# A change to a kernel

A Trainium2 kernel in raw Bass. Each change is traced through the code before it is run; then its result is given, and at the end why.

## The inputs

From the reference program:

~~~python
D_MODEL = 1024
BATCH = 1
SEQ = 1024
DEPTH = 1
DEC_BATCH = 8
DEC_SEQ = 1
PAST_LEN = 1024
PAGE_SIZE = 128
NSA_HEADS = 8
NSA_KV_HEADS = 2
HEAD_DIM = 64
NSA_GROUP = NSA_HEADS // NSA_KV_HEADS
NSA_WIDTH = NSA_HEADS * HEAD_DIM
KV_WIDTH = NSA_KV_HEADS * HEAD_DIM
CMP_BLOCK = 32
SLC_BLOCK = 64
SLC_TOPN = 16
WINDOW = 512
QUERY_BLOCK = 128
ATTN_SCALE = HEAD_DIM ** -0.5
RET_HEADS = 8
RET_KDIM = 64
RET_VDIM = 64
RET_WIDTH = RET_HEADS * RET_VDIM
RET_CHUNK = 128
ROPE_BASE = 10000.0
REL_BUCKETS = 32
REL_MAX_DIST = 1024
EPS = 1e-6
MIX_WIDTH = NSA_WIDTH + RET_WIDTH
SPLIT_WIDTHS = (NSA_WIDTH, KV_WIDTH, KV_WIDTH, KV_WIDTH, KV_WIDTH, KV_WIDTH, KV_WIDTH,
                3 * NSA_HEADS, NSA_WIDTH, RET_HEADS * RET_KDIM, RET_HEADS * RET_KDIM, RET_WIDTH, RET_WIDTH)
IN_WIDTH = sum(SPLIT_WIDTHS)
SPLIT_POINTS = tuple(int(v) for v in np.cumsum(SPLIT_WIDTHS)[:-1])
kernel_name = 'hybrid_nsa_retention_step'
_drawn_inputs = setup_inputs
def setup_inputs(seed: int = 0) -> dict:
    key = jax.random.key(seed)
    ks = jax.random.split(key, 24)
    n_pages = PAST_LEN // PAGE_SIZE
    n_phys = (DEC_BATCH * n_pages * 5) // 4
    win_buf = min(WINDOW, PAST_LEN)
    nrm = lambda k, shape, scale: jax.random.normal(k, shape, jnp.float32) * scale
    pool = (n_phys, PAGE_SIZE, NSA_KV_HEADS, HEAD_DIM)
    flat_in = CMP_BLOCK * HEAD_DIM
    return {
        'x_prompt': nrm(ks[0], (BATCH, SEQ, D_MODEL), 1.0),
        'x_sample': nrm(ks[1], (DEC_BATCH, DEC_SEQ, D_MODEL), 1.0),
        'cache_cmp_k': nrm(ks[2], pool, 1.0),
        'cache_cmp_v': nrm(ks[3], pool, 1.0),
        'cache_slc_k': nrm(ks[4], pool, 1.0),
        'cache_slc_v': nrm(ks[5], pool, 1.0),
        'cache_win_k': nrm(ks[6], (DEC_BATCH, win_buf, NSA_KV_HEADS, HEAD_DIM), 1.0),
        'cache_win_v': nrm(ks[7], (DEC_BATCH, win_buf, NSA_KV_HEADS, HEAD_DIM), 1.0),
        'state_ret': nrm(ks[8], (DEC_BATCH, RET_HEADS, RET_KDIM, RET_VDIM), 1.0),
        'page_table': jax.random.permutation(ks[9], n_phys)[:DEC_BATCH * n_pages].reshape(DEC_BATCH, n_pages).astype(jnp.int32),
        'norm_g': 1.0 + nrm(ks[10], (D_MODEL,), 0.02),
        'w_in': nrm(ks[11], (D_MODEL, IN_WIDTH), D_MODEL ** -0.5),
        'q_norm_g': 1.0 + nrm(ks[12], (HEAD_DIM,), 0.02),
        'k_norm_g': 1.0 + nrm(ks[13], (HEAD_DIM,), 0.02),
        'cmp_pe_k': nrm(ks[14], (CMP_BLOCK, HEAD_DIM), 0.1),
        'cmp_w1_k': nrm(ks[15], (flat_in, HEAD_DIM), flat_in ** -0.5),
        'cmp_w2_k': nrm(ks[16], (HEAD_DIM, HEAD_DIM), HEAD_DIM ** -0.5),
        'cmp_pe_v': nrm(ks[17], (CMP_BLOCK, HEAD_DIM), 0.1),
        'cmp_w1_v': nrm(ks[18], (flat_in, HEAD_DIM), flat_in ** -0.5),
        'cmp_w2_v': nrm(ks[19], (HEAD_DIM, HEAD_DIM), HEAD_DIM ** -0.5),
        'rel_bias': nrm(ks[20], (REL_BUCKETS, NSA_HEADS), 0.5),
        'ret_gn_g': 1.0 + nrm(ks[21], (RET_WIDTH,), 0.02),
        'w_out': nrm(ks[22], (MIX_WIDTH, D_MODEL), MIX_WIDTH ** -0.5),
    }
def setup_inputs(seed=0):
    import zlib
    import numpy as np
    out = dict(_drawn_inputs(seed))
    spreads = {}
    factors = {'cache_slc_k': 6.616,
     'cache_slc_v': 5.36,
     'q_norm_g': 8.0,
     'k_norm_g': 2.808,
     'cmp_pe_k': 8.0,
     'cmp_pe_v': 6.726,
     'rel_bias': 2.704,
     'ret_gn_g': 7.542}
    for name, (base, spread) in spreads.items():
        noise = np.random.default_rng([zlib.crc32(name.encode()), seed]).standard_normal(out[name].shape)
        drawn = base * np.exp(spread * noise) if base else spread * noise
        out[name] = jnp.asarray(drawn.astype(out[name].dtype))
    for name, factor in factors.items():
        out[name] = (out[name] * factor).astype(out[name].dtype)
    return out
~~~

## The kernel

This version passes the check below. Parts that the changes do not touch are left out, as marked.

~~~python
import math
from contextlib import ExitStack
import numpy as np
import concourse.bass as bass
from concourse import mybir
from concourse.alu_op_type import AluOpType as ALU
ACT = mybir.ActivationFunctionType
AX = mybir.AxisListType.X
F32 = mybir.dt.float32
F32R = mybir.dt.float32r
I32 = mybir.dt.int32
P = 128
D = 1024
T = 1024
TT = T // P
NT = TT + 1
B = 8
ROWS = T + B
KT = D // P
H, HKV, G, HD = 8, 2, 4, 64
# ... lines 21 to 27 left out
C_Q, C_KV, C_WG, C_ZN, C_QR, C_KR, C_VR, C_ZR = 0, 512, 1024, 1304, 1816, 2328, 2840, 3352
GROUPS = [("qr", C_QR, 512), ("kr", C_KR, 512), ("vr", C_VR, 512), ("zr", C_ZR, 512),
          ("q", C_Q, 512), ("wg", C_WG, 280), ("kv", C_KV, 512), ("zn", C_ZN, 512)]
KIND = [g[0] for g in GROUPS]
NG = len(GROUPS)
CB = 32
NBP = T // CB
NBS = B * NBP
L_FULL, L_SLC, L_SWIN, L_SCMP = T + P, T, WIN, NBP
O_FULL, O_SLC = 0, L_FULL
L_SKEW = P * (L_FULL + 1) + T
# ... lines 39 to 43 left out
L_TABLE = O_BLK + 35 * CB
N_HOT = -(-L_TABLE // 512)
# ... lines 46 to 49 left out
def rows_of(t):
    return P if t < TT else B
def view(ap, *dims):
    return bass.AP(ap.tensor, ap.offset, [list(ap.ap[0])] + [list(d) for d in dims])
# ... lines 54 to 66 left out
class Memory:
    def __init__(self, nc, at):
        self.nc, self.at = nc, at
    def put(self, name, shape, dtype=F32):
        size = (4 * int(np.prod(shape[1:])) + 31) // 32 * 32
        tensor = self.nc.alloc_sbuf_tensor_at(name, list(shape), dtype, offset=self.at)
        self.at += size
        return tensor
class Shared:
    def __init__(self, nc):
        self.nc, self.semaphores = nc, []
    def semaphore(self, name):
        self.semaphores.append(self.nc.alloc_semaphore(name=name))
# ... lines 80 to 85 left out
def layout(nc, s):
    m = Memory(nc, 16512)
    s.ident = m.put("ident", [P, P])
# ... lines 89 to 95 left out
    s.kh = m.put("k_high", [P, 2, HKV, T], F32R)
    s.k_region = 16512 + 3 * 1024
    s.kl = m.put("k_low", [P, 2, HKV, T], F32R)
    s.v_region = m.at
    s.v = m.put("v_nat", [P, 2, TT, KVW])
    s.rq_region = m.at
    s.qs = m.put("q_stack", [P, H, T], F32R)
    m.at = s.rq_region
# ... lines 104 to 106 left out
    s.kct = m.put("kct", [P, 2, T])
# ... lines 108 to 111 left out
    s.wraw = m.put("w_raw", [P, KT, 512])
    s.wh = m.put("w_high", [P, KT, 512], F32R)
    s.wl = m.put("w_low", [P, KT, 512], F32R)
    s.st_region = m.at
# ... lines 116 to 121 stand in the diff
    s.kgain = tail.put("k_gain", [P, HD])
    s.pet = tail.put("pe_t", [P, 2, CB])
    s.raw_a = Memory(nc, s.w_region).put("raw_pages_a", [P, FIRST, PAGES, P])
    s.c_first = [nc.alloc_semaphore(name=f"c_first{u}") for u in range(FIRST)]
def stores_of(kind, t):
    if kind == "zr" or kind == "zn":
# ... lines 128 to 131 left out
def project(nc, s, io):
    m = Memory(nc, s.k_region)
    rope = m.put("rope", [P, 2, NT, HD])
    rot = m.put("rotated", [P, 2, 512])
    first = Memory(nc, m.at)
# ... lines 137 to 139 left out
    assert first.at <= s.rq_region
    XS = 4
    first.at = s.rq_region + 4 * NT * 512
# ... lines 143 to 150 left out
    qdt = Memory(nc, s.kct_region + 4096).put("qt_decayed", [P, 2, 4, P])
    ktz = m.put("kt_zeroed", [P, H, P])
    scd = m.put("scores", [P, H, P])
    kd = m.put("k_decayed", [P, 512])
# ... lines 155 to 160 stand in the diff
    kgain, pet = s.kgain, s.pet
    qd = Memory(nc, s.k_region).put("q_doubled", [P, 2, D])
# ... lines 163 to 168 stand in the diff
        c[i % 2] += stores_of(kind_of(i), i % NT)
        stored.append(c)
    with ExitStack() as ctx:
        sem = s.semaphore
# ... lines 173 to 179 stand in the diff
            sem("r_turned"), sem("r_qt"), sem("r_qdt"), sem("r_scored"), sem("r_scd"))
        r_kd, r_faded, v_copied, r_out, r_grown, r_state = (
            sem("r_kd"), sem("r_faded"), sem("v_copied"), sem("r_out"), sem("r_grown"), sem("r_state"))
        cen_ready, gn_sq, gn_mean, gn_root, gn_done = (
            sem("cen_ready"), sem("gn_squared"), sem("gn_mean"), sem("gn_root"), sem("gn_done"))
# ... lines 185 to 192 left out
        ident_ready, stat_set, sum_ready, mean_ready, root_ready = (
            sem("ident_ready"), sem("stat_set"), sem("sum_ready"), sem("mean_ready"), sem("root_ready"))
        norm_ready, turned, high_ready, low_ready = (
            sem("norm_ready"), sem("turned"), sem("high_ready"), sem("low_ready"))
        hot_in, mask_set, tab_out, tab_kept, tab_stored = sem("one_hot_in"), sem("mask_set"), sem("tab_out"), sem("tab_kept"), sem("tab_stored")
        block = ctx.enter_context(nc.Block())
        nq = rows_of
        norm_index = lambda kind, t: {"q": 0, "wg": NT, "kv": 2 * NT}[kind] + t
# ... lines 201 to 206 stand in the diff
                    sp.dma_start(s.wraw[:, k, 0:w], io["w_in"][P * k:P * k + P, c0:c0 + w]).then_inc(w_in[k], 16)
            def load_x(t):
                if t >= XS:
                    sp.wait_ge(turned, 2 * (t - XS + 1))
                src = io["xp"][P * t:P * t + P, :] if t < TT else io["xs"]
                sp.dma_start(xt[0:rows_of(t), t % XS, :], src).then_inc(x_in[t % XS], 16)
# ... lines 213 to 216 left out
            sp.wait_ge(w_in[KT - 3], 16)
# ... lines 218 to 225 left out
            sp.wait_ge(tab_kept, N_HOT)
            sp.dma_start(io["table"], tab[:]).then_inc(tab_stored, 16)
            sp.wait_ge(tab_stored, 16)
# ... lines 229 to 232 left out
            for kv, pe_dram in enumerate((io["cmp_pe_k"], io["cmp_pe_v"])):
# ... lines 234 to 238 left out
            for g in range(NG):
                if 1 <= g < NG - 1:
                    load_w(g + 1)
                for t in range(NT):
                    i, kind, slot, n = g * NT + t, KIND[g], (g * NT + t) % 2, rows_of(t)
# ... lines 244 to 251 left out
                    if kind in ("qr", "kr") and t == TT:
                        sp.wait_ge(rot_added, i + 1)
                        src = s.qr if kind == "qr" else s.kr
                        sp.dma_start(io["ret_rows"][g], src[0:B, TT, :]).then_inc(rows_in, 16)
                    if kind == "vr" and t == TT:
                        sp.wait_ge(v_copied, NT)
                        sp.dma_start(io["ret_rows"][2], vr[0:B, t % 2, :]).then_inc(rows_in, 16)
# ... lines 259 to 262 left out
                    if kind == "zr":
# ... lines 264 to 278 left out
                    if kind == "wg" and stores_of(kind, t):
                        sp.wait_ge(k_norm, norm_index(kind, t) + 1)
                        sp.wait_ge(k_copied, t + 1)
                        for j in range(2):
                            if t < TT:
                                to = (io["p_win_k"], io["p_win_v"])[j][r0 - (T - WIN):r0 - (T - WIN) + P, :]
# ... lines 285 to 287 left out
                    if kind == "kv":
                        sp.wait_ge(k_norm, norm_index(kind, t) + 1)
                        sp.wait_ge(k_copied, NT + t + 1)
                        for j, name in enumerate(("cmp_k", "cmp_v", "slc_k", "slc_v")):
                            to = io["prompt_out"][name][r0:r0 + n, :] if t < TT else io["sample_out"][name]
                            sp.dma_start(to, s.st[0:n, slot, KVW * j:KVW * j + KVW]).then_inc(st_stored[slot], 16)
            sp.wait_ge(rows_in, 48)
# ... lines 295 to 298 left out
        def _(pool):
            nc.gpsimd.memset(relx[32:33, :], MASK).then_inc(mask_set, 1)
            pool.wait_ge(mask_set, 1)
            nc.gpsimd.memset(s.ident[:], 0.0).then_inc(ident_ready, 1)
            pool.wait_ge(ident_ready, 1)
            nc.gpsimd.affine_select(out=s.ident[:], in_=s.ident[:], compare_op=ALU.not_equal, fill=1.0, base=0,
                                    pattern=[[-1, P]], channel_multiplier=1).then_inc(ident_ready, 1)
            nc.gpsimd.memset(s.gates[:], 0.0).then_inc(state_set, 1)
            nc.gpsimd.memset(s.qfull[:], 0.0).then_inc(state_set, 1)
            def x_root(t):
                n = rows_of(t)
# ... lines 310 to 319 left out
            for g in range(NG):
                for t in range(NT):
                    i, kind, n = g * NT + t, KIND[g], rows_of(t)
                    if kind in ("qr", "kr"):
# ... lines 324 to 326 left out
                        if g == 0 and t == TT:
                            pool.wait_ge(tab_stored, 16)
# ... lines 329 to 331 left out
                        nc.gpsimd.tensor_tensor(to[0:n, t, :], rot[0:n, 0, :], rot[0:n, 1, :], ALU.add).then_inc(rot_added, 1)
                    if kind == "vr":
# ... lines 334 to 354 left out
        def post_evac_kind(i):
            return kind_of(i) in ("wg", "kv", "q")
        turns_before = lambda kind, t: {"q": 2 * t, "wg": 2 * NT + t, "kv": 3 * NT + 2 * t}[kind]
        @block.scalar
        def _(act):
            own = Chain(act, a_steps)
            def split_w(g, some=range(KT)):
                w = GROUPS[g][2]
                for k in some:
                    act.wait_ge(w_in[k], 16 * (g + 1))
                    if g >= 1:
                        act.wait_ge(w_used, KT * (g - 1) + k + 1)
                    nc.scalar.activation(s.wh[:, k, 0:w], s.wraw[:, k, 0:w], ACT.Copy).then_inc(w_high, 1)
            def stage_free(i):
                if stored[i][i % 2]:
# ... lines 370 to 376 stand in the diff
                        act.wait_ge(r_grown, t - 1)
                    nc.scalar.activation(vr[0:n, t % 2, :], ps, ACT.Copy).then_inc(v_copied, 1)
                if kind in ("zr", "zn"):
                    act.wait_ge(projected, i + 1)
# ... lines 381 to 384 left out
                if kind == "wg":
                    act.wait_ge(projected, i + 1)
# ... lines 387 to 393 left out
                    nc.scalar.activation(s.gates[0:n, t, :], ps[:, 256:280], ACT.Copy).then_inc(gates_raw, 1)
                    v_to = s.v[:, 1, t, :] if t < TT else s.vnew[0:B, 1, :]
                    own.step(nc.scalar.activation(v_to, ps[:, KVW:2 * KVW], ACT.Copy))
                    nc.scalar.activation(s.st[0:n, i % 2, KVW:2 * KVW], ps[:, KVW:2 * KVW], ACT.Copy).then_inc(k_copied, 1)
                if kind == "kv":
                    act.wait_ge(projected, i + 1)
# ... lines 400 to 404 left out
                    own.step(nc.scalar.activation(v_to, ps[:, 3 * KVW:4 * KVW], ACT.Copy))
                    own.step(nc.scalar.activation(s.st[0:n, i % 2, 0:2 * KVW], ps[:, 0:2 * KVW], ACT.Copy))
                    own.sync()
                    nc.scalar.activation(s.st[0:n, i % 2, 3 * KVW:4 * KVW], ps[:, 3 * KVW:4 * KVW], ACT.Copy).then_inc(k_copied, 1)
                if kind == "q":
                    act.wait_ge(projected, i + 1)
                    if t:
                        act.wait_ge(k_mean, t)
                    else:
                        act.wait_ge(gn_mean, TT)
                        act.wait_ge(rows_in, 48)
                    nc.scalar.activation(s.sq[0:n, :], ps, ACT.Square).then_inc(k_sq, 1)
            def high(bank, to, scale=1.0):
                nc.scalar.activation(to, bank, ACT.Copy, scale=scale).then_inc(k_high, 1)
            def post(i):
                kind, t = kind_of(i), i % NT
# ... lines 421 to 440 left out
            def square(t):
                n = rows_of(t)
                act.wait_ge(x_in[t % XS], 16 * (t // XS + 1))
                if t == 0:
                    act.wait_ge(stat_set, 1)
                else:
# ... lines 447 to 452 stand in the diff
                    j = 2 * t + half
                    act.wait_ge(turned, j + 1)
                    nc.scalar.activation(s.xh[:, 4 * half:4 * half + 4, P * t:P * t + n],
                                         view(s.ps[:, 3 + j % 3, 0:1], [P, 4], [1, n]), ACT.Copy).then_inc(high_ready, 1)
            act.dma_start(relx[0:32, :], io["rel_bias"]).then_inc(hot_in, 16)
            act.dma_start(hot[:], io["c_hot"]).then_inc(hot_in, 16)
            _, c0, w0 = GROUPS[0]
            for k in range(KT):
                act.dma_start(s.wraw[:, k, 0:w0], io["w_in"][P * k:P * k + P, c0:c0 + w0]).then_inc(w_in[k], 16)
# ... lines 462 to 465 left out
            split_w(0, range(0, 4))
            square(1)
            split_w(0, range(4, KT))
            square(2)
            x_high(1)
            for g in range(NG):
                for t in range(NT):
                    i = g * NT + t
                    if g == 0 and t + 3 < NT:
# ... lines 475 to 482 stand in the diff
                            act.wait_ge(r_scored, 2 * t)
                        nc.scalar.activation(qt[:], view(s.ps[:, 3, :], [P, 4], [1, P]), ACT.Copy).then_inc(r_qt, 1)
                        for e in range(2):
                            at = slice(HD * e, HD * e + HD)
                            nc.scalar.activation(ktz[at, e:H:2, :], view(s.ps[at, 4, :], [P, 4], [1, P]), ACT.Copy).then_inc(r_qt, 1)
                    if KIND[g] == "zn" and t == 0:
# ... lines 489 to 491 left out
                    if KIND[g] == "vr" and t >= 1:
                        act.wait_ge(cen_ready, t)
# ... lines 494 to 498 left out
        def _(dve):
            own = Chain(dve, v_steps)
            def split_w(g, some=range(KT)):
                w = GROUPS[g][2]
                for k in some:
                    dve.wait_ge(w_high, KT * g + k + 1)
                    nc.vector.tensor_tensor(s.wl[:, k, 0:w], s.wraw[:, k, 0:w], f32(s.wh[:, k, 0:w]),
# ... lines 506 to 513 stand in the diff
                        dve.wait_ge(rot_added, i)
                    own.step(nc.vector.tensor_tensor(view(rot[0:n, 0, :], [HD, H], [1, HD]), view(ps, [HD, H], [1, HD]),
                                                     view(rope[0:n, 0, t, :], [0, H], [1, HD]), ALU.mult))
                    for half in range(2):
# ... lines 518 to 525 left out
                    dve.sem_inc(free, 1)
                if kind == "vr":
                    dve.wait_ge(v_copied, t + 1)
                    dve.sem_inc(free, 1)
                if kind == "zr":
# ... lines 531 to 542 left out
                    dve.sem_inc(free, 1)
                if kind == "zn":
                    dve.wait_ge(silu, NT + t + 1)
                    dve.sem_inc(free, 1)
                if kind in ("wg", "kv", "q"):
# ... lines 548 to 553 left out
                    own.step(nc.vector.tensor_reduce(s.stat[0:n, 0:heads], view(s.sq[0:n, 0:1], [HD, heads], [1, HD]), AX, ALU.add))
                    own.sync()
                    nc.vector.tensor_scalar(s.stat[0:n, 8:8 + heads], s.stat[0:n, 0:heads], 1.0 / HD, EPS,
                                            ALU.mult, ALU.add).then_inc(k_mean, 1)
# ... lines 558 to 593 left out
                    dve.sem_inc(free, 1)
            def post(i):
                kind, t = kind_of(i), i % NT
# ... lines 597 to 622 left out
            def mean(t):
                n = rows_of(t)
                dve.wait_ge(sum_ready, t + 1)
                nc.vector.tensor_scalar(s.stat[0:n, 16 + t:17 + t], s.stat[0:n, t:t + 1], 1.0 / D, EPS,
                                        ALU.mult, ALU.add).then_inc(mean_ready, 1)
            def norm(t):
                n = rows_of(t)
# ... lines 630 to 633 left out
            def x_low(t):
                n = rows_of(t)
                for half in range(2):
                    j = 2 * t + half
                    dve.wait_ge(high_ready, j + 1)
# ... lines 639 to 649 stand in the diff
            for j in range(2):
                keep_table(j)
            x_low(0)
            split_w(0, range(0, 4))
            mean(1)
            split_w(0, range(4, 6))
            norm(1)
            split_w(0, range(6, KT))
            mean(2)
            x_low(1)
            for g in range(NG):
                for t in range(NT):
                    i = g * NT + t
                    if g == 0:
# ... lines 664 to 671 left out
                            own.step(nc.vector.tensor_scalar(s.gain[:, 0:1], s.gain[:, 0:1], HD ** -0.5, None, ALU.mult))
                        if t + 2 < NT:
                            x_low(t + 2)
                        if 1 <= t < N_HOT - 1:
# ... lines 676 to 682 stand in the diff
                        if t >= 2:
                            dve.wait_ge(r_out, t - 1)
                        dve.wait_ge(r_qt, 3 * t + 1)
                        nc.vector.tensor_tensor(qdt[:, t % 2, :, :], view(s.ps[:, 3, :], [P, 4], [1, P]), qdec[:], ALU.mult).then_inc(r_qdt, 1)
                    if KIND[g] == "vr" and t >= 1:
# ... lines 688 to 690 left out
                        for e in range(2):
                            at = slice(HD * e, HD * e + HD)
                            ins = nc.vector.tensor_tensor(state[at, e:H:2, :], faded[at, e:H:2, :],
                                                          view(s.ps[at, 3, HD * e:HD * e + 1], [P, 4], [1, HD]), ALU.add)
# ... lines 695 to 697 left out
                    if KIND[g] == "vr" and t < TT:
                        for e in range(2):
                            dve.wait_ge(r_scored, 2 * t + e + 1)
                            nc.vector.tensor_tensor(scd[:, e:H:2, :], view(s.ps[:, 5 + e, :], [P, 4], [1, P]),
                                                    dec[:, e:H:2, :], ALU.mult).then_inc(r_scd, 1)
                    if KIND[g] == "vr" and t >= 1:
                        retention_norm(nc, s, dve, own, cen, P, s.ps[:, 7, :], r_out, t, gn_done, t - 1, cen_ready, gn_sq, gn_mean)
                    evac(i)
                    if i >= 1 and post_evac_kind(i - 1):
                        post(i - 1)
            own.sync()
# ... lines 709 to 734 stand in the diff
                else:
                    ins.then_inc(projected, 1)
            def turn_ret(t):
# ... lines 738 to 743 left out
                for bank, src in ((3, s.qr), (4, s.kr)):
                    for j in range(4):
                        last = nc.tensor.transpose(s.ps[:, bank, P * j:P * j + P], src[:, t, P * j:P * j + P], s.ident[:])
                last.then_inc(r_turned, 1)
            def score(t):
                pe.wait_ge(r_qt, 3 * (t + 1))
                if t >= 1:
# ... lines 751 to 756 stand in the diff
                    last.then_inc(r_scored, 1)
            def out_ret(c):
                pe.wait_ge(v_copied, c + 1)
                pe.wait_ge(r_scd, 2 * (c + 1))
                pe.wait_ge(r_qdt, c + 1)
                if c >= 1:
                    pe.wait_ge(r_state, c)
                    pe.wait_ge(cen_ready, c)
                for h in range(H):
                    out = s.ps[:, 7, HD * h:HD * h + HD]
                    nc.tensor.matmul(out, scd[:, h, :], vr[:, c % 2, HD * h:HD * h + HD], start=True, stop=False)
                    last = nc.tensor.matmul(out, qdt[:, c % 2, h // 2, :], state[:, h, :], start=False, stop=True)
                last.then_inc(r_out, 1)
            def grow(c):
# ... lines 771 to 776 left out
                for j in range(4):
                    last = nc.tensor.matmul(s.ps[:, 3, P * j:P * j + P], kd[:, P * j:P * j + P], vr[:, c % 2, P * j:P * j + P],
                                            start=True, stop=True)
                last.then_inc(r_grown, 1)
            def post(i):
                kind, t = kind_of(i), i % NT
                n = rows_of(t)
                st = s.st[0:n, i % 2, :]
                one = s.ident[0:n, 0:n]
# ... lines 786 to 819 left out
            def turn_x(t):
                n = rows_of(t)
                pe.wait_ge(norm_ready, t + 1)
                for half in range(2):
# ... lines 824 to 826 left out
                    for c in range(4):
                        k = 4 * half + c
                        last = nc.tensor.transpose(s.ps[:, 3 + j % 3, P * c:P * c + n],
                                                   xt[0:n, t % XS, P * k:P * k + P], s.ident[0:n, 0:n])
                    last.then_inc(turned, 1)
            def table(j):
                if j >= 2:
                    pe.wait_ge(tab_kept, j - 1)
                w = min(512, L_TABLE - 512 * j)
                nc.tensor.matmul(s.ps[0:H, 6 + j % 2, 0:w], relx[:], hot[:, 512 * j:512 * j + w], start=True, stop=True).then_inc(tab_out, 1)
            pe.wait_ge(ident_ready, 2)
# ... lines 838 to 842 left out
            for i in range(n_idx):
                kind, t = kind_of(i), i % NT
                if kind == "qr":
# ... lines 846 to 850 left out
                    if 1 <= t < N_HOT - 1:
# ... lines 852 to 855 left out
                elif kind == "vr":
# ... lines 857 to 867 left out
                    if t >= 1:
                        grow(t - 1)
                        out_ret(t - 1)
                    if 0 < t < TT:
# ... lines 872 to 877 stand in the diff
    heads = lambda ap: view(ap, [HD, H], [1, HD])
    dve.wait_ge(out_sem, out_value)
    if free_value >= 1:
        dve.wait_ge(free_sem, free_value)
    own.step(nc.vector.tensor_reduce(s.stat[0:n, 0:H], heads(bank[0:n]), AX, ALU.add))
# ... lines 883 to 885 left out
    nc.vector.tensor_tensor(heads(cen[0:n, 0:1]), heads(bank[0:n]), view(s.stat[0:n, 16:17], [1, H], [0, HD]),
                            ALU.subtract).then_inc(cen_ready, 1)
    dve.wait_ge(gn_sq, out_value)
    own.step(nc.vector.tensor_reduce(s.stat[0:n, 0:H], heads(s.sq[0:n, 0:1]), AX, ALU.add))
    own.sync()
    nc.vector.tensor_scalar(s.stat[0:n, 8:16], s.stat[0:n, 0:H], 1.0 / HD, EPS, ALU.mult, ALU.add).then_inc(gn_mean, 1)
# ... lines 892 to 894 left out
def persistent_compressed(nc, s):
    m = Memory(nc, s.kct_region)
# ... lines 897 to 902 left out
    s.short = Memory(nc, s.rq_region + 4 * H * T).put("bias_short", [P, H, 2 * NBP])
# ... lines 904 to 909 left out
    s.full = Memory(nc, s.w_region - 4 * TT * H * P).put("bias_full", [P, TT, H, P])
# ... lines 911 to 915 left out
def compress(nc, s, io):
    m = Memory(nc, s.x_region)
# ... lines 918 to 928 left out
    kcs = Memory(nc, s.w_region + 4 * FIRST * PAGES * P).put("kcs", [P, CB, ALL])
# ... lines 930 to 935 left out
    with ExitStack() as ctx:
        sem = s.semaphore
# ... lines 938 to 952 left out
        def load_pages(engine, u, some, loaded):
# ... lines 954 to 956 left out
            for p in some:
# ... lines 958 to 966 left out
        def bank_of(i):
# ... lines 968 to 986 left out
        def _(pool):
# ... lines 988 to 1002 left out
            for j, (_, n) in enumerate(tiles):
# ... lines 1004 to 1008 left out
        def _(act):
# ... lines 1010 to 1012 left out
            for i in by_act:
                act.wait_ge(turned, i + 1)
                nc.scalar.activation(kept_at(i), bank_of(i), ACT.Copy).then_inc(evacuated_a, 1)
# ... lines 1016 to 1021 left out
            for kv in range(2):
                act.wait_ge(first_out, 2 * kv + 2)
                own.step(nc.scalar.activation(shift[:, kv:kv + 1], s.ps[:, 4 + kv, ALL - 1:ALL], ACT.Copy))
                own.sync()
                nc.scalar.activation(hid[:, kv, :], s.ps[:, 4 + kv, 0:NBS + NBP], ACT.Silu, bias=shift[:, kv:kv + 1]).then_inc(silu_out, 1)
                if kv == 1:
                    act.wait_ge(key_turned, 1)
                    nc.scalar.activation(s.ck_h[:], view(s.ps[:, KEYS, 2 * P:2 * P + 1], [P, HKV], [1, NBP]), ACT.Copy).then_inc(key_high, 1)
                for j, (_, n) in enumerate(tiles):
# ... lines 1031 to 1033 left out
                    elif j < 2:
                        own.step(nc.scalar.activation(s.cvs[:, j, :], s.ps[:, OUT_BANK[j], 0:KVW], ACT.Copy))
            own.sync()
        @block.vector
        def _(dve):
# ... lines 1039 to 1044 left out
            def evacuate(u):
# ... lines 1046 to 1048 left out
                for half in range(2):
# ... lines 1050 to 1053 left out
                    nc.vector.tensor_copy(kept_at(i), bank_of(i)).then_inc(evacuated, 1)
            def key_means():
                for j, (_, n) in enumerate(tiles):
                    dve.wait_ge(squared, j + 1)
                    own.step(nc.vector.tensor_reduce(stat[0:n, 8 * j:8 * j + 2], view(sq[0:n, j, 0:1], [HD, 2], [1, HD]), AX, ALU.add))
                    own.sync()
                    nc.vector.tensor_scalar(stat[0:n, 8 * j + 4:8 * j + 6], stat[0:n, 8 * j:8 * j + 2], 1.0 / HD, EPS, ALU.mult, ALU.add).then_inc(meaned, 1)
            def key_norms():
                for j, (_, n) in enumerate(tiles):
# ... lines 1063 to 1091 left out
        def _(pe):
# ... lines 1093 to 1099 left out
            def turn_half(i):
# ... lines 1101 to 1107 left out
                for j in range(4):
                    last = nc.tensor.transpose(s.ps[:, i % 3, P * j:P * j + P], raw(u)[:, 4 * half + j, :], s.ident[:])
# ... lines 1110 to 1127 left out
            def second(kv):
# ... lines 1129 to 1133 left out
                for j, (c0, n) in enumerate(tiles):
                    nc.tensor.matmul(s.ps[0:n, OUT_BANK[j], 0:KVW], hid[:, kv, c0:c0 + n], w2[:, kv, :], start=True, stop=True).then_inc(second_out, 1)
            def turn_keys():
                pe.wait_ge(normed, 1)
                for j in range(2):
                    nc.tensor.transpose(s.ps[:, KEYS, P * j:P * j + P], nat[:, j, :], s.ident[:])
                for h in range(HKV):
                    at = 2 * P + P * h
                    last = nc.tensor.transpose(s.ps[:, KEYS, at:at + NBP], dup[0:NBP, h, :, :].rearrange("p a d -> p (a d)"), s.ident[0:NBP, 0:NBP])
# ... lines 1143 to 1154 left out
def attend_prompt(nc, s, io):
    RP, BANKS = 3, (4, 5, 7)
    m = Memory(nc, s.x_region)
    lf = m.put("full_logits", [P, H, T])
# ... lines 1159 to 1174 left out
    for t in range(TT):
        for br in ("f", "w"):
            n = t + 1 if br == "f" else min(t, WIN // P) + 1
            gi = len(groups)
            if br == "f":
                units.append((t, "c", 0, 2))
                due.append(len(items))
            before = len(items)
            if gi:
                items += [(gi - 1, b) for b in range(groups[gi - 1][3])]
                if groups[gi - 1][1] == "f":
                    items.append((gi - 1, "c"))
# ... lines 1187 to 1190 left out
            groups.append((t, br, first_unit, n))
# ... lines 1192 to 1195 left out
    items_to = [max(k for k, it in enumerate(items) if it[0] == gi and it[1] != "c") + 1 for gi in range(n_g)]
# ... lines 1197 to 1216 left out
    with ExitStack() as ctx:
        sem = s.semaphore
# ... lines 1219 to 1222 left out
        weighed, out_kept, scaled, parted = sem("weighed"), sem("a_out_kept"), sem("a_scaled"), sem("a_parted")
# ... lines 1224 to 1235 left out
        def _(sp):
# ... lines 1237 to 1256 left out
            sp.dma_start(io["y"][T - P:T, 0:512], yt[:, (TT - 1) % 2, :]).then_inc(s.y_last, 16)
# ... lines 1258 to 1260 left out
        def _(pool):
# ... lines 1262 to 1266 left out
            for gi, (t, br, _, _) in enumerate(groups):
# ... lines 1268 to 1273 left out
                pool.wait_ge(parted, 3 * t + (2 if br == "f" else 3))
                nc.gpsimd.tensor_tensor(y, y, part[:, gi % 2, :], ALU.add).then_inc(y_added, 1)
# ... lines 1276 to 1281 left out
        def _(act):
# ... lines 1283 to 1296 left out
            def keep(k):
# ... lines 1298 to 1302 left out
                nc.scalar.activation(pt[:, k % RP, 0, :], bank(k, 0), ACT.Copy).then_inc(taken_a, 1)
            def keep_out(gi):
# ... lines 1305 to 1307 left out
                nc.scalar.activation(ot[:, gi % 2, :], s.ps[:, 6, :], ACT.Copy).then_inc(out_kept, 1)
            nc.scalar.activation(one[:], s.ident[:], ACT.Copy).then_inc(edge_kept, 1)
            act.wait_ge(edge_set, 2)
            nc.scalar.activation(edge_r[:], edge[:], ACT.Copy).then_inc(edge_kept, 1)
# ... lines 1312 to 1324 left out
        def _(dve):
# ... lines 1326 to 1331 left out
            def bias(u):
# ... lines 1333 to 1349 left out
                else:
# ... lines 1351 to 1359 left out
                    nc.vector.tensor_tensor_reduce(out=columns(lg[:, h, 0:1]), in0=columns(pair[:, 0:1]), in1=view(full[:, TT - n, h, 0:1], [H * P, n], [1, P]), scale=-1.0, scalar=-FLOOR,
                                                   op0=ALU.add, op1=ALU.min, accum_out=st[:, S_MIN + H * j + h:S_MIN + H * j + h + 1]).then_inc(biased, 1)
# ... lines 1362 to 1385 left out
            def c_out(k):
# ... lines 1387 to 1393 left out
                dve.sem_inc(parted, 1)
            def branch_out(gi):
# ... lines 1396 to 1412 left out
                dve.sem_inc(parted, 1)
# ... lines 1414 to 1528 left out
def finish(nc, s, io):
# ... lines 1530 to 1598 left out
    with ExitStack() as ctx:
        sem = s.semaphore
# ... lines 1601 to 1605 left out
        w_in = [sem(f"o_w_second{k}") for k in range(KT)]
# ... lines 1607 to 1609 left out
        w_high, w_low, y_high, projected, added = sem("o_w_high"), sem("o_w_low"), sem("o_y_high"), sem("o_projected"), sem("o_added")
# ... lines 1611 to 1634 left out
        def _(sp):
# ... lines 1636 to 1644 left out
            def load_x(t):
# ... lines 1646 to 1648 left out
                sp.dma_start(xr[0:rows_of(t), t % 2, :], src).then_inc(x_in[t % 2], 16)
            def store(t):
                sp.wait_ge(added, done_of(t))
                to = io["yp"][P * t:P * t + P, :] if t < TT else io["ys"]
                sp.dma_start(to, out[0:rows_of(t), t % 2, :]).then_inc(stored[t % 2], 16)
            sp.dma_start(dram(io["scratch"], 0, [24, B], [1, 24]), s.gates[0:B, TT, :]).then_inc(gates_out, 16)
            load_x(0)
            for k in range(KT):
                sp.wait_ge(w_low, k + 1)
                sp.dma_start(raw[:, k, :], io["w_out"][P * k:P * k + P, 512:1024]).then_inc(w_in[k], 16)
# ... lines 1659 to 1666 left out
            for t in range(TT):
# ... lines 1668 to 1683 left out
                if t == 4:
                    load_values(sp, 5, range(PAGES))
                    load_window_values(sp, 5)
                    sp.dma_start(ys[:, 1, :], io["zn"][T:ROWS, :]).then_inc(ys_in, 16)
# ... lines 1688 to 1698 left out
        def _(pool):
# ... lines 1700 to 1706 left out
            for half in range(2):
# ... lines 1708 to 1713 left out
                nc.gpsimd.tensor_copy(both[at, :], s.ident[at, at]).then_inc(zero_c, 1)
# ... lines 1715 to 1738 left out
        def _(act):
            def split_w(g, k):
                act.wait_ge(w_in[k] if g else s.w_first[k], 16)
                nc.scalar.activation(wh[:, k, 512 * g:512 * g + 512], raw[:, k, :], ACT.Copy).then_inc(w_high, 1)
            def keep_keys(b):
# ... lines 1744 to 1746 left out
                nc.scalar.activation(ktr[:, b % 2, 512:1024], bank("k", b, 1), ACT.Copy).then_inc(taken_a, 1)
            def high(t):
                n = rows_of(t)
                if t >= 2:
                    act.wait_ge(projected, done_of(t - 2))
                for half in range(2):
                    act.wait_ge(turned, turn_of["y", t, half] + 1)
                    nc.scalar.activation(yh[:, t % 2, 4 * half:4 * half + 4, 0:n],
                                         view(bank("y", t, half)[:, 0:1], [P, 4], [1, n]), ACT.Copy).then_inc(y_high, 1)
# ... lines 1756 to 1787 left out
        def _(dve):
# ... lines 1789 to 1806 left out
            def add(i):
                t, g = ORDER[i]
                n = rows_of(t)
                dve.wait_ge(projected, i + 1)
# ... lines 1811 to 1815 left out
                tt(out[cols], s.ps[0:n, 6 + i % 2, :], xr[cols], ALU.add).then_inc(added, 1)
            def state_new():
# ... lines 1818 to 1824 left out
                nc.vector.scalar_tensor_tensor(rs[:], rs[:], s.small[:, S_GAM1:S_GAM1 + 1], rp[:], ALU.mult, ALU.add).then_inc(st_ready, 1)
            def state_read():
# ... lines 1827 to 1829 left out
                nc.vector.tensor_reduce(ro[:], view(rp[:, 0, 0:1], [1, HD], [HD, HD // 2]), AX, ALU.add).then_inc(ro_ready, 1)
            def retained_norm():
# ... lines 1832 to 1844 left out
                ts(rstat[:, 2:3], rstat[:, 0:1], 1.0 / HD, EPS, ALU.mult, ALU.add).then_inc(mean, 1)
# ... lines 1846 to 1918 left out
            def chosen():
                dve.wait_ge(o_out, 1)
                for c in range(G):
# ... lines 1922 to 1925 left out
                    nc.vector.scalar_tensor_tensor(on[at, 0, :, :], halves[:, :, 1, :], s.small[at, S_SEL + 3:S_SEL + 4], on[at, 1, :, :],
                                                   ALU.mult, ALU.add).then_inc(o_sel, 1)
# ... lines 1928 to 1975 left out
        def _(pe):
# ... lines 1977 to 2021 left out
            def proj(i, some=range(KT)):
# ... lines 2023 to 2035 left out
                if some[-1] == KT - 1:
                    last.then_inc(projected, 1)
            def turn_weights():
# ... lines 2039 to 2049 left out
                nc.tensor.transpose(to[:, 384:384 + R_], pc[:].rearrange("p a c -> p (a c)"), s.ident[0:R_, 0:R_]).then_inc(turned, 1)
# ... lines 2051 to 2114 left out
    with nc.psum_tensor("ps", [P, 8, 512], F32) as ps:
        s.ps = ps
# ... lines 2117 to 2131 left out
    half = HD // 2
# ... lines 2133 to 2207 left out
~~~

## The check

Each version is built for the chip and then run in the instruction-level simulator with its race detector on. The run must end, and the outputs must be finite and agree with the reference within bounds. A version can fail by a data race, a semaphore race, a deadlock, NaN or inf, wrong values, a read of memory that it has not written, or a refusal by the build. The simulator fills memory that was never written with NaN and refuses most reads of bytes that still belong to an earlier tile.

## Change 1, to the kernel above

~~~diff
--- before.py
+++ after.py
@@ -116,6 +116,8 @@
     s.st = m.put("stage", [P, 2, 512])
     s.sq = m.put("squares", [P, 512])
     s.stat = m.put("stats", [P, 64])
+    s.xrow = m.put("x_sample_turned", [P, KT, B])
+    s.to_rows = m.put("to_rows", [P, B])
     assert m.at <= SB_END, m.at
     tail = Memory(nc, SB_END)
     s.pages = tail.put("page_row", [1, B * PAGES], I32)
@@ -155,6 +157,9 @@
     state = m.put("state", [P, H, HD])
     faded = m.put("state_faded", [P, H, HD])
     cen = m.put("centred", [P, 512])
+    folds = [m.put("row_parts_early", [P, 512]), Memory(nc, s.rq_region + 4 * H * T).put("row_parts_late", [P, 512])]
+    fold = lambda g: folds[g // 4]
+    PART_BANK = 5
     vr = Memory(nc, s.kct_region).put("v_ret", [P, 2, 512])
     assert m.at <= s.rq_region
     m.at = s.k_region
@@ -163,6 +168,13 @@
     n_idx = NG * NT
     G_ = {k: KIND.index(k) for k in KIND}
     kind_of = lambda i: KIND[i // NT]
+    bank_of, uses = [], []
+    for i in range(n_idx):
+        allowed = (0, 1, 2) if i < NT or kind_of(i) == "vr" else (0, 1, 2, 6, 7)
+        last_use = {b: max((j for j, c in enumerate(bank_of) if c == b), default=-1) for b in allowed}
+        bank_of.append(min(allowed, key=lambda b: (last_use[b], b)))
+        uses.append(bank_of[:-1].count(bank_of[-1]))
+    uses_up_to = lambda b, g: bank_of[0:NT * g].count(b)
     stored = [[0, 0]]
     for i in range(n_idx):
         c = list(stored[-1])
@@ -173,7 +185,8 @@
         w_in = [sem(f"w_in{k}") for k in range(KT)]
         table_in, tables_in, w_high, w_low, w_used = sem("page_table_in"), sem("tables_in"), sem("w_high_ready"), sem("w_low_ready"), sem("w_used")
         projected, rows_in, = sem("projected"), sem("ret_rows_out")
-        bank_free = [sem(f"bank_free{b}") for b in range(3)]
+        bank_free = {b: sem(f"bank_free{b}") for b in (0, 1, 2, 6, 7)}
+        part_set, parted, parts_kept, rows_turned = sem("row_part_bank_set"), sem("row_parts"), sem("row_parts_kept"), sem("x_rows_turned")
         st_stored = [sem(f"st_stored{b}") for b in range(2)]
         rot_ready, rot_added = sem("rot_ready"), sem("rot_added")
         r_turned, r_qt, r_qdt, r_scored, r_scd = (
@@ -201,6 +214,8 @@
         @block.sync
         def _(sp):
             def load_w(g):
+                if g >= 2:
+                    sp.wait_ge(parted, g - 1)
                 for k in range(KT):
                     sp.wait_ge(w_low, KT * (g - 1) + k + 1)
                     _, c0, w = GROUPS[g]
@@ -370,7 +385,7 @@
                     act.wait_ge(st_stored[i % 2], 16 * stored[i][i % 2])
             def evac(i):
                 kind, t = kind_of(i), i % NT
-                n, ps = rows_of(t), s.ps[0:rows_of(t), i % 3, :]
+                n, ps = rows_of(t), s.ps[0:rows_of(t), bank_of[i], :]
                 if kind == "vr":
                     act.wait_ge(projected, i + 1)
                     if t >= 2:
@@ -447,6 +462,15 @@
                     act.wait_ge(sum_ready, t)
                 nc.scalar.activation(junk[0:n, :], xt[0:n, t % XS, :], ACT.Square,
                                      accum_out=s.stat[0:n, t:t + 1]).then_inc(sum_ready, 1)
+            def keep_parts(g):
+                w = GROUPS[g][2]
+                act.wait_ge(parted, g)
+                act.wait_ge(projected, g * NT)
+                if g == 1:
+                    act.wait_ge(tab_stored, 16)
+                if g == 4:
+                    act.wait_ge(rows_in, 48)
+                nc.scalar.activation(fold(g)[:, 0:w], s.ps[:, PART_BANK, 0:w], ACT.Copy).then_inc(parts_kept, 1)
             def x_high(t):
                 n = rows_of(t)
                 for half in range(2):
@@ -475,8 +499,10 @@
                         square(t + 3)
                     if g == 0 and t + 2 < NT:
                         x_high(t + 2)
+                    if t == (TT if g == 0 or KIND[g] == "vr" else TT - 1) and g + 1 < NG:
+                        split_w(g + 1)
                     if t == TT and g + 1 < NG:
-                        split_w(g + 1)
+                        keep_parts(g + 1)
                     if KIND[g] == "vr" and t < TT:
                         act.wait_ge(r_turned, t + 1)
                         if t >= 1:
@@ -506,8 +532,8 @@
                                             ALU.subtract).then_inc(w_low, 1)
             def evac(i):
                 kind, t = kind_of(i), i % NT
-                n, ps = rows_of(t), s.ps[0:rows_of(t), i % 3, :]
-                free = bank_free[i % 3]
+                n, ps = rows_of(t), s.ps[0:rows_of(t), bank_of[i], :]
+                free = bank_free[bank_of[i]]
                 if kind in ("qr", "kr"):
                     dve.wait_ge(projected, i + 1)
                     if i >= 1:
@@ -639,11 +665,18 @@
                     cols = (slice(None), slice(4 * half, 4 * half + 4), slice(P * t, P * t + n))
                     nc.vector.tensor_tensor(s.xl[cols], view(s.ps[:, 3 + j % 3, 0:1], [P, 4], [1, n]), f32(s.xh[cols]),
                                             ALU.subtract).then_inc(low_ready, 1)
+                    if t == TT:
+                        nc.vector.tensor_copy(s.xrow[:, 4 * half:4 * half + 4, :], view(s.ps[:, 3 + j % 3, 0:1], [P, 4], [1, n])).then_inc(rows_turned, 1)
+                if t == TT:
+                    dve.wait_ge(rows_turned, 3)
+                    nc.vector.memset(s.ps[:, PART_BANK, :], 0.0).then_inc(part_set, 1)
             def keep_table(j):
                 dve.wait_ge(tab_out, j + 1)
                 w = min(512, L_TABLE - 512 * j)
                 nc.vector.tensor_copy(tab[:, 512 * j:512 * j + w], s.ps[0:H, 6 + j % 2, 0:w]).then_inc(tab_kept, 1)
             nc.vector.memset(s.stat[:], 0.0).then_inc(stat_set, 1)
+            dve.wait_ge(ident_ready, 2)
+            nc.vector.tensor_reduce(s.to_rows[:], view(s.ident[:, 0:1], [1, B], [32, 4]), AX, ALU.add).then_inc(rows_turned, 1)
             dve.wait_ge(scale_in, 32)
             mean(0)
             norm(0)
@@ -676,7 +709,7 @@
                             keep_table(t + 1)
                     if i == 2 * NT:
                         dve.wait_ge(tables_in, 128)
-                    if t == TT and g + 1 < NG:
+                    if t == (TT if g == 0 or KIND[g] == "vr" else TT - 1) and g + 1 < NG:
                         split_w(g + 1)
                     if KIND[g] == "vr" and t < TT:
                         dve.wait_ge(r_turned, t + 1)
@@ -709,26 +742,50 @@
             dve.wait_ge(k_low, 4 * NT)
         @block.tensor
         def _(pe):
+            def sample_rows(g):
+                w = GROUPS[g][2]
+                if g >= 2:
+                    pe.wait_ge(parts_kept, g - 1)
+                else:
+                    pe.wait_ge(part_set, 1)
+                for r in range(2):
+                    for c in range(4):
+                        k = 4 * r + c
+                        pe.wait_ge(w_in[k], 16 * (g + 1))
+                        last = nc.tensor.matmul(s.ps[32 * c:32 * c + B, PART_BANK, 0:w], s.xrow[:, k, :], s.wraw[:, k, 0:w],
+                                                start=(r == 0), stop=(r == 1))
+                last.then_inc(parted, 1)
             def proj(i, some=range(KT)):
                 g, t = i // NT, i % NT
                 n, w = rows_of(t), GROUPS[g][2]
-                if i >= 3 and some[0] == 0:
-                    pe.wait_ge(bank_free[i % 3], (i - 3) // 3 + 1)
+                out = s.ps[0:n, bank_of[i], 0:w]
+                last_tile = TT if g == 0 else TT - 1
+                if some[0] == 0:
+                    if uses[i]:
+                        pe.wait_ge(bank_free[bank_of[i]], uses[i])
+                    if bank_of[i] >= 6 and g == 1:
+                        pe.wait_ge(tab_kept, N_HOT)
+                    if bank_of[i] >= 6 and kind_of(i) == "zr":
+                        pe.wait_ge(r_scd, 2 * TT)
+                        pe.wait_ge(cen_ready, TT)
+                if g and t == TT:
+                    pe.wait_ge(parts_kept, g)
+                    nc.tensor.matmul(out, s.to_rows[:], fold(g)[:, 0:w], start=True, stop=True).then_inc(projected, 1)
+                    return
                 if g == 0 and some[0] == 0:
                     pe.wait_ge(low_ready, 2 * (t + 1))
                 for k in some:
                     if t == 0:
                         pe.wait_ge(w_low, KT * g + k + 1)
                     rows = slice(P * t, P * t + n)
-                    out = s.ps[0:n, i % 3, 0:w]
                     nc.tensor.matmul(out, s.xh[:, k, rows], s.wh[:, k, 0:w], start=(k == 0), stop=False)
                     nc.tensor.matmul(out, s.xh[:, k, rows], s.wl[:, k, 0:w], start=False, stop=False)
                     ins = nc.tensor.matmul(out, s.xl[:, k, rows], s.wh[:, k, 0:w], start=False, stop=(k == KT - 1))
-                    if t == TT and k < KT - 1:
+                    if t == last_tile and k < KT - 1:
                         ins.then_inc(w_used, 1)
                 if some[-1] < KT - 1:
                     return
-                if t == TT:
+                if t == last_tile:
                     ins.then_inc(w_used, 1)
                     pe.wait_ge(w_used, KT * (g + 1))
                     pe.sem_inc(projected, 1)
@@ -751,6 +808,9 @@
                     pe.wait_ge(r_scd, 2 * t)
                 else:
                     pe.wait_ge(state_set, 4)
+                    pe.wait_ge(parts_kept, KIND.index("vr"))
+                    for b in (6, 7):
+                        pe.wait_ge(bank_free[b], uses_up_to(b, KIND.index("vr")))
                 for e in range(2):
                     for j in range(4):
                         last = nc.tensor.matmul(s.ps[:, 5 + e, P * j:P * j + P], ktz[:, 2 * j + e, :], qt[:, j, :], start=True, stop=True)
@@ -872,6 +932,8 @@
                         proj(i, range(5, KT))
                 else:
                     proj(i)
+                if t == (TT if kind == "vr" else 7 if i < NT else 4) and i // NT + 1 < NG:
+                    sample_rows(i // NT + 1)
                 if i >= 1 and post_evac_kind(i - 1):
                     post(i - 1)
 def retention_norm(nc, s, dve, own, cen, n, bank, out_sem, out_value, free_sem, free_value, cen_ready, gn_sq, gn_mean):
~~~

### Trace

1. The hunks in order.
   - layout: adds `s.xrow` [P, 8, 8] (256 B) and `s.to_rows` [P, 8] (32 B).
   - project memory: `folds`, early (2048 B after `cen`) and late (`rq_region + 32768`); `PART_BANK = 5`.
   - bank table: `bank_of`, `uses`, `uses_up_to`.
   - semaphores: `bank_free` for 0, 1, 2, 6, 7; `part_set`, `parted`, `parts_kept`, `rows_turned`.
   - SP `load_w`: waits `parted >= g-1` from g = 2.
   - ACT: `ps` by `bank_of`; `keep_parts`; `split_w(g+1)` moves to tile 7 except in groups 0 and vr.
   - DVE: `free` by bank; x_low(8) fills `xrow` and zeroes bank 5; `to_rows` is built; `split_w` moves.
   - PE: `sample_rows`, a changed `proj`, waits in score(0), a call after proj at t = 7, 4 or 8.

2. Space. The early fold costs 2048 B under `assert m.at <= s.rq_region`. The layout grows by 288 B under `SB_END`. Neither total can be formed, since lines 21 to 27, 89 to 95 and 137 to 160 are partly left out. No fault is shown.

3. Bank rotation by hand. i = 0..8 use 0,1,2,0,1,2,0,1,2. For i = 9 the least recently used is 6, then 7, 0, 1, 2, 6 (i=14), 7 (i=15), 0 (i=16), 1 (i=17). In vr, i = 18 takes 2, 19 takes 0, 20 takes 1, and so on; i = 26 takes 1. zr starts i = 27 on 6 and 28 on 7. `uses[14]` is 1, so proj(14) waits `bank_free[6] >= 1`, given by evac(9). The reuse distance never falls below 3. Each evac raises its own bank's semaphore once, in DVE order, so the counts are exact.

4. Do banks 6 and 7 collide with their other users? Tables: i = 9 and 10 wait `tab_kept, N_HOT`, which DVE raises with each copy out. Scores use 5 and 6, and out_ret uses 7: score(0) waits `bank_free[6]` and `[7]` at `uses_up_to(b, 2)` = 2 each, covering i = 9, 14 and 10, 15. zr waits `r_scd >= 16` and `cen_ready >= 8`; the subtract that raises `cen_ready` is the last printed read of bank 7. Closed for printed users. The PE post body (786 to 819) is left out, so its banks are not visible; nothing is concluded from it.

5. First fill of bank 5. In x_low(8), j = 16 and 17, banks 4 and 5. DVE waits `high_ready` 17 and 18, so ACT has read both. The two `tensor_copy` instructions and the `to_rows` reduce bring `rows_turned` to 3; the memset waits 3. The Trainium skill says VectorE is strict FIFO, but a semaphore is needed for a dependency through memory; that wait is present. The memset raises `part_set`, which sample_rows(1) waits on, thereby also seeing `xrow` and `to_rows`. The reduce reads `ident` after `ident_ready >= 2`. Its view [1,8],[32,4] sums ident[p, b+32c], giving 1 exactly at p = b+32c. Right.

6. Does `start=True` in one quadrant destroy another's partial? Outputs are at partitions 0, 32, 64 and 96, eight rows each. The Trainium skill (PSUM page) gives the zero region as bank × written quadrants. So r = 0 starts four separate groups and r = 1 (k = 4..7) adds to each. The fold adds the four quadrants. All eight k are covered once: k = 4r + c. Both operands are F32 with at most 512 columns; the TensorE page allows output start partitions 0/32/64/96. Legal.

7. Partitions 8..31 of each quadrant are copied by `keep_parts` too. For g = 1, 2 they hold the memset zeros. From g = 3 they hold old scores, since score writes bank 5 on all 128. `to_rows` is 0 there, and 0 times a finite score adds 0. No unwritten byte is read. Columns 0:w of each group are freshly written in the useful rows, with w = 280 for wg on both sides.

8. Bank 5 handover. sample_rows(g) waits `parts_kept >= g-1`; ACT's copy waits `parted >= g`. score(0) waits `parts_kept >= 2`, and keep_parts(2) is in ACT's (1, 8). sample_rows(3) follows out_ret(7), which waited `r_scd >= 16`, so DVE's last score read is over.

9. Fold reuse. keep_parts(g+1) waits `projected >= 9(g+1)`. Is that count exact? Tile 7 now ends with the `w_used` wait and one `sem_inc`; tile 8 gives one increment from the fold matmul. A split vr call at t = 8 would give extra ones, but `proj(i, range(5, KT))` stands under `if 0 < t < TT`, so its final part is not called at 8. Any earlier partial call lies in left-out lines. The early fold waits `tab_stored` at g = 1 before taking old table space. The late fold covers bytes 32768..34816, which is `kr` tile 7 if `qr` and `kr` are the two 18432 B tiles; `rows_in >= 48` and `projected >= 36` come after turn_ret(7) and grow(7) on PE.

10. Weights. sample_rows(2) at i = 13 reads `wraw` after `w_in[k] >= 48`; load_w(3) waits `parted >= 2` before overwriting. load_w(1) needs no such wait, because group 0 has no sample_rows. `w_used` per group is still 8: group 0 counts at tile 8, others at tile 7. ACT's split_w(g+1) waits 8g+k+1, after the last tile that reads `wh[k]` and `wl[k]`; past group 0, tile 8 no longer reads them. Group zn frees the `wraw` space for pages; ACT reached it only through keep_parts(7), which waited `parted >= 7`.

11. Deadlock, first trip: PE at i = 7 waits `part_set` (DVE t = 6) and `w_in >= 32`. load_w(1) needs `w_low >= 8`, given early. If its left-out call follows the table store, `tab_kept` must reach N_HOT first; the visible lengths 1152+1024+512+32 and 35 * 32 suggest about 8 tables, the last issued at t = 6, though the offsets are left out. No cycle is shown.

12. Middle trip, g = 4: ACT at t = 7 waits `w_used` from proj(43). That proj needs a bank freed at least three tiles back and DVE through t = 5. All of those precede. No cycle.

13. Case vr, t = 8: ACT does split_w(3), then keep_parts(3), before evac(26). PE must pass grow(7) and out_ret(7) to reach sample_rows(3). out_ret(7) needs `v_copied` 8, `r_scd` 16, `r_qdt` 8, `r_state` 7 and `cen_ready` 7, all from t = 7 work. The `gn_sq` 8 that DVE wants comes from ACT later and PE does not need it. DVE's split_w(3) needs only ACT's split, which precedes keep_parts. No cycle.

14. Weighing. No printed line gives a fault. The riskiest new access is the use of bank 5 around the scores, closed by `pe.wait_ge(parts_kept, KIND.index("vr"))` and by the `r_scd` wait inside out_ret(7). What remains open is the left-out post body's banks and the space totals. The forecast is that the version passes.

Verdict before the run: it passes the check (chance of passing: 77 in 100).

### Result

The version passed the check.

## Why change 1 passed

A near version deadlocked:

~~~text
DeadlockException: Deadlock detected!
simulate(): machine quiescent with 12 timeline(s) still parked — deadlock:
  Core 0: PE waits for ACT, ACT waits for PE.
  Core 0: PE is stuck at I-4049 (EventSemaphore, just before kernel.py:816): r_qt (Sem146) is 21 and must be >= 24. ACT I-1280 (Activation, kernel.py:510) would add 1, but comes 6 instructions after I-1271, where ACT is stuck; 2 more instructions would add to it.
  Core 0: ACT is stuck at I-1271 (Activation, kernel.py:382): w_used (Sem129) is 21 and must be >= 22. PE I-4089 (Matmult, kernel.py:783) would add 1, but comes 35 instructions after I-4049, where PE is stuck; 42 more instructions would add to it.
[cut]
~~~

From that version to this one:

~~~diff
--- before.py
+++ after.py
@@ -500,5 +500,5 @@
                     if g == 0 and t + 2 < NT:
                         x_high(t + 2)
-                    if t == (TT - 1 if g else TT) and g + 1 < NG:
+                    if t == (TT if g == 0 or KIND[g] == "vr" else TT - 1) and g + 1 < NG:
                         split_w(g + 1)
                     if t == TT and g + 1 < NG:
@@ -710,5 +710,5 @@
                     if i == 2 * NT:
                         dve.wait_ge(tables_in, 128)
-                    if t == (TT - 1 if g else TT) and g + 1 < NG:
+                    if t == (TT if g == 0 or KIND[g] == "vr" else TT - 1) and g + 1 < NG:
                         split_w(g + 1)
                     if KIND[g] == "vr" and t < TT:
~~~

The easiest place to break is vr tile 7, because the PE projects it in two parts with the score between them. The message shows this order: the PE stands before `pe.wait_ge(r_qt, 3 * (t + 1))`, needing 24 for t = 7, and the matmul that would raise `w_used` comes 35 instructions later. The last part is `proj(i, range(5, KT))`.

In the near version, ACT runs `split_w(3)` at vr t = 7. Its wait is `KT * (g - 1) + k + 1` = 16 + k + 1. The first part of the projection, k = 0 to 4, has brought `w_used` to 21. ACT stops at k = 5, needing 22. Its three `r_qt` increments for tile 7, from 21 to 24, stand after `split_w` in program order. ACT waits for the second part, the PE waits for ACT, and neither moves.

The passing version has `if t == (TT if g == 0 or KIND[g] == "vr" else TT - 1) and g + 1 < NG:`. At t = 7 ACT issues the `qt` and `ktz` copies first. `score(7)` and the rest of the projection run, and `w_used` reaches 24. ACT waits for those values only at t = 8. The rule comes from the code and the message: an in-order stream may not wait for work that lies behind a wait on its own later instruction.

The trace in hindsight. The forecast was right, but the trace did not close the risk that the near version's run shows. Step 13 decided least badly: it shows no cycle at vr t = 8. It never asks why vr is exempt from `TT - 1`, though step 9 had quoted the split projection `proj(i, range(5, KT))`. The missing test was `r_qt` 21 against 24 and `w_used` 21 against 22 at t = 7.



Step 11 rested on a guess at the table count, steps 2 and 4 left the space totals and the banks of PE `post` open, and step 9 took the early fold's overlap with the table without printed offsets. The pass settles the space doubt at the build, and the bank and cycle doubts for the simulator only; chip behaviour was not run.

To carry over. When a wait for another engine's progress is moved one tile earlier in an in-order stream, check each group whose partner splits that tile's work around a wait on this stream, and compare the semaphore counts at the split.
